# A change to a kernel

A Trainium2 kernel in raw Bass. Each change is traced through the code before it is run; then its result is given, and at the end why.

## The inputs

From the reference program:

~~~python
D_MODEL = 1024
BATCH = 1
SEQ = 256
DEPTH = 2
HEAD_DIM = 64
N_HEADS = D_MODEL // HEAD_DIM
SB_HEADS = N_HEADS // 2
NSA_HEADS = N_HEADS - SB_HEADS
NSA_KV_GROUPS = 2
FOX_HEADS = N_HEADS
CMP_LEN = 32
CMP_STRIDE = 16
SEL_LEN = 64
SEL_TOP = 16
WINDOW = 512
N_BRANCH = 3
Q_BLOCK = 128
ROPE_THETA = 500000.0
ROT_DIM = HEAD_DIM // 4
D_FF = 256 * ((8 * D_MODEL // 3 + 255) // 256)
CONV_WIDTH = 3
NORM_EPS = 1e-6
N_EVEN = (DEPTH + 1) // 2
N_ODD = DEPTH // 2
SB_W = SB_HEADS * HEAD_DIM
NSA_QW = NSA_HEADS * HEAD_DIM
NSA_KVW = NSA_KV_GROUPS * HEAD_DIM
EVEN_SPLITS = (SB_W, SB_W, SB_W, NSA_QW) + (NSA_KVW,) * 6 + (NSA_HEADS * N_BRANCH,)
EVEN_IN = sum(EVEN_SPLITS)
FOX_W = FOX_HEADS * HEAD_DIM
ODD_SPLITS = (FOX_W, FOX_W, FOX_W, FOX_HEADS)
ODD_IN = sum(ODD_SPLITS)
N_A_LAYERS = DEPTH // 2
N_B_LAYERS = DEPTH - N_A_LAYERS
D_FF_2 = 2816
A_HEADS = 8
A_KEY_DIM = 128
A_VAL_DIM = D_MODEL // A_HEADS
A_FORGET_DIM = A_HEADS * A_KEY_DIM
A_CHUNK = 64
B_GROUPS = 3
def setup_inputs(seed=0):
    out = dict(first_inputs(seed))
    for name, value in second_inputs(seed + 1).items():
        if name != "x":
            out[name + "_2"] = value
    return out
def setup_inputs(seed=0):
    import zlib
    import numpy as np
    out = dict(_drawn_inputs(seed))
    spreads = {}
    factors = {'ev_cmp_pos_k': 8.0, 'ffn_conv_b': 3.286, 'k_gain_2': 4.075, 'b_q_gain_2': 3.897}
    for name, (base, spread) in spreads.items():
        noise = np.random.default_rng([zlib.crc32(name.encode()), seed]).standard_normal(out[name].shape)
        drawn = base * np.exp(spread * noise) if base else spread * noise
        out[name] = jnp.asarray(drawn.astype(out[name].dtype))
    for name, factor in factors.items():
        out[name] = (out[name] * factor).astype(out[name].dtype)
    return out
~~~

## The kernel

This version passes the check below. Parts that the changes do not touch are left out, as marked.

~~~python
import math
from contextlib import ExitStack
import numpy as np
import concourse.bass as bass
from concourse import mybir
P = 128
T = 256
D = 1024
KT = D // P
DFF = 2816
CW = 256
NJ = DFF // CW
# ... lines 13 to 15 left out
DH = 64
# ... lines 17 to 30 left out
def constants():
    c = {}
    idx = np.arange(P)
# ... lines 34 to 55 left out
    st = (idx[:, None] < idx[None, :])
    one = np.ones((P, P), bool)
    keep = np.concatenate([st, one, st], 1)
    c["sb_negkeep"] = np.where(keep, -1.0, 0.0).astype(np.float32)
    c["sb_bias"] = np.where(keep, 0.0, NEG).astype(np.float32)
    c["suffix"] = (idx[:, None] >= idx[None, :]).astype(np.float32)
    tpos = (np.arange(2)[None, :, None] * P + idx[:, None, None])
    ok = (np.arange(N_CMP) * 16 + 31)[None, None, :] <= tpos
    c["cmp_bias"] = np.where(ok, 0.0, NEG).astype(np.float32).reshape(P, 2 * N_CMP)
    c["cmp_keep"] = ok.astype(np.float32).reshape(P, 2 * N_CMP)
    lv = [np.eye(P, dtype=bool)]
    for b in (64, 32, 16, 8, 4, 2, 1):
        s, t = idx[:, None] // b, idx[None, :] // b
# ... lines 69 to 79 stand in the diff
    msk = np.zeros((16, 3, 384), np.float32)
    for g, (w, dil) in enumerate(((128, 1), (512, 4), (2048, 16))):
        okd = (dist >= 0) & (dist <= w) & (dist % dil == 0)
        dd = np.clip(dist, 0, w).astype(np.int32)
        large = 16 + (np.log(np.maximum(dd, 1) / 16) / math.log(2048 / 16) * 16).astype(np.int32)
        bucket = np.where(dd < 16, dd, np.minimum(large, 31))
        hot[bucket[okd], g, u[okd]] = 1.0
        msk[:, g, :] = np.where(okd, 0.0, NEG)[None, :]
    c["hot"] = hot.reshape(32, 3 * 384)
    c["rel_mask"] = msk.reshape(16, 3 * 384)
    packed = {"ident": c["ident"]}
# ... lines 91 to 99 left out
BLOCK_CONSTS = {
    "even": ("causal", "cmp_bias", "cmp_keep", "cos", "sin", "rot", "dup", "rotdup", "sb_bias", "sb_negkeep",
             "suffix"),
    "fox": ("causal",), "hgrn": ("level",), "kv": ("block64",), "dilated": ("block64",),
}
def build(nc, A, out, plan=PLAN):
    ctx = ExitStack()
    with ctx:
        names = [0]
        def sb(name, shape, dt=F32):
            return ctx.enter_context(nc.sbuf_tensor(name, shape, dt))
        def sem(name):
            return ctx.enter_context(nc.semaphore(name))
        ring = [sb(f"ring{i}", [P, 2048]) for i in range(RING)]
        x = sb("x", [P, KT, T])
        hi = [sb(f"hi{i}", [P, 2048], F32R) for i in range(RING)]
# ... lines 116 to 123 stand in the diff
        convv = sb("convv", [P, 2, CONV_ROWS])
        eps_c, one_c = sb("eps_c", [P, 1]), sb("one_c", [P, 1])
        mean_d = sb("mean_d", [P, P])
        zero16 = sb("zero16", [1, P], BF16)
        ident = sb("ident", [P, P])
        bank = [ctx.enter_context(nc.psum_tensor(f"bank{i}", [P, 512], F32)) for i in range(8)]
        arena = sb("arena", [P, ARENA])
        top = [0]
        def take(*shape, at=None):
            n = int(np.prod(shape))
            o = top[0] if at is None else at
            top[0] = o + n
            assert top[0] <= ARENA, top[0]
            v = arena[:, o:o + n]
            if len(shape) == 2:
                return v.rearrange("p (a b) -> p a b", a=shape[0])
            if len(shape) == 3:
                return v.rearrange("p (a b c) -> p a b c", a=shape[0], b=shape[1])
            return v
# ... lines 143 to 159 left out
        lo_ok = {"V": sem("lo_ok_v"), "P": sem("lo_ok_p")}
        xh_new = sem("xh_new")
        gh_ok = sem("gh_ok")
        chunk_mul = sem("chunk_mul")
# ... lines 164 to 183 left out
        def cols(w, c0, n=CW):
            return ("cols", w, c0, n)
        W = {
            "ev_in": A["ev_w_in"], "ev_out": A["ev_w_out"], "od_in": A["od_w_in"], "od_out": A["od_w_out"],
            "hg_in": A["a_w_in_2"], "hg_out": A["a_w_out_2"], "kv": A["w_kv_2"], "dq": A["b_w_q_2"],
            "do": A["b_w_o_2"],
        }
        ffn_in = {"conv0": A["ffn_w_in"][0], "conv1": A["ffn_w_in"][1]}
        ffn_out = {"conv0": A["ffn_w_out"][0], "conv1": A["ffn_w_out"][1]}
        for i in range(4):
            ffn_in[f"glu{i}"] = A["ffn_w_in_2"][i // 2, i % 2]
            ffn_out[f"glu{i}"] = A["ffn_w_out_2"][i // 2, i % 2]
# ... lines 196 to 202 stand in the diff
            "kv": [cols("kv", CW * c) for c in range(24)],
            "dilated": [cols("dq", CW * c) for c in range(12)] + [cols("do", CW * c) for c in range(4)],
            "final": [],
        }
        info = {}
        n_chunk = n_y = n_x = n_ff = n_st = n_xg = n_sq = 0
        def prep(block, y):
            nonlocal n_x, n_st, n_xg, n_sq
# ... lines 211 to 270 left out
        def split_hi(act, n, it=0):
            act.wait_ge(chunk_in[n % RING], 16 * (n // RING + 1) + 16 * (CHUNKS_TURN // RING) * it)
            if n >= RING:
                act.wait_ge(chunk_mul, n - RING + 1 + CHUNKS_TURN * it)
            nc.scalar.activation(hi[n % RING][:, 0:words[n]], ring[n % RING][:, 0:words[n]], ACT.Copy).then_inc(hi_ok, 1)
        def split_lo(eng, ns, n, it=0):
            eng.wait_ge(hi_ok, n + 1 + CHUNKS_TURN * it)
            w = words[n]
            ns.tensor_tensor(lo[n % RING][:, 0:w], ring[n % RING][:, 0:w], hi[n % RING][:, 0:w].bitcast(F32),
                             ALU.subtract).then_inc(lo_ok[lo_by[n]], 1)
        def hi_until(act, n):
            while done_hi[0] <= min(n, total_chunks - 1):
                split_hi(act, done_hi[0])
                done_hi[0] += 1
        def lo_until(dve, n):
            while done_lo[0] <= min(n, total_chunks - 1):
                if lo_by[done_lo[0]] == "V":
                    split_lo(dve, nc.vector, done_lo[0])
                done_lo[0] += 1
        def alpha(b):
            return 0.5 if b.startswith("glu") else 1.0
        before = {plan[i + 1] if i + 1 < len(plan) else "end": plan[i] for i in range(len(plan))}
        def slot(n, width=CW, of=None):
            return (ring if of is None else of)[n % RING][:, 0:KT * width].rearrange("p (k n) -> p k n", k=KT)
        def product(out_, lh, ll, rh, rl, start, stop, **kw):
            nc.tensor.matmul(out_, lh, rh, start=start, stop=False, **kw)
            nc.tensor.matmul(out_, lh, rl, start=False, stop=False, **kw)
            return nc.tensor.matmul(out_, ll, rh, start=False, stop=stop, **kw)
        class Soft:
            def __init__(self, tag, units, ns, att, pt, nm, rr, copies):
                self.units, self.ns, self.att, self.pt, self.nm, self.rr = units, ns, att, pt, nm, rr
                self.lag = 3 if ns == 1 else 2
                self.nr = len(att)
                self.copies = copies
                self.before = {"pe": {}, "dve": {}, "act": {}}
                self.qk = sem(tag + "_qk")
                self.masked = sem(tag + "_masked")
                self.max = sem(tag + "_max")
                self.exp = sem(tag + "_exp")
                self.rec = sem(tag + "_rec")
                self.p = sem(tag + "_p")
                self.turned = sem(tag + "_turned")
                self.ptok = sem(tag + "_pt")
                self.pv = sem(tag + "_pv")
                self.oh = sem(tag + "_oh")
                self.o = sem(tag + "_o")
        def soft_pe(pe, s):
            U, ns = len(s.units), s.ns
            def pv(w):
                u, g = divmod(w, ns)
                un = s.units[u]
                ob, pb = bank[6 + un["pair"] % 2], un["pb"]
                pe.wait_ge(s.ptok, w + 1)
                if un["first"] and pb == 0 and g == 0 and un["pair"] >= 2:
                    pe.wait_ge(s.o, un["pair"] - 1)
# ... lines 326 to 332 left out
                nc.tensor.matmul(ob[pb:pb + DH, P:T], sub["v"][1], q[:, T:384], start=False,
                                 stop=un["last"] and g == ns - 1, skip_group_check=True).then_inc(s.pv, 1)
            for i in range(U + s.lag):
                if i in s.before["pe"]:
                    s.before["pe"][i](pe)
                if i < U:
                    if s.units[i].get("ready") is not None:
                        pe.wait_ge(*s.units[i]["ready"])
                    for g in range(ns):
# ... lines 342 to 346 left out
                        cum = s.units[i].get("cum")
# ... lines 348 to 356 left out
                if j >= 0:
                    pe.wait_ge(s.p, j + 1)
                    for g in range(ns):
# ... lines 360 to 362 left out
                        B = bank[3 + w % 2]
# ... lines 364 to 366 left out
                        nc.tensor.transpose(B[:, T:384], e[:, P:T], ident[:, :]).then_inc(s.turned, 1)
# ... lines 368 to 370 left out
        def soft_dve(dve, s):
            U, ns = len(s.units), s.ns
            nrec = [0]
            def weights(u):
                un = s.units[u]
                dve.wait_ge(s.exp, u + 1)
                r = s.rr[:, u % 4, 2:4]
                nc.vector.reciprocal(r, s.rr[:, u % 4, 0:2]).then_inc(s.rec, 1)
                nrec[0] += 1
                dve.wait_ge(s.rec, nrec[0])
                if un.get("gate") is not None:
                    nc.vector.tensor_tensor(r, r, un["gate"], ALU.mult).then_inc(s.rec, 1)
                    nrec[0] += 1
                    dve.wait_ge(s.rec, nrec[0])
                e = s.att[u % s.nr]
                nc.vector.tensor_scalar(e[:, :, 0:T], e[:, :, 0:T], s.rr[:, u % 4, 3:4], None, ALU.mult)
                nc.vector.tensor_scalar(e[:, :, T:384], e[:, :, T:384], s.rr[:, u % 4, 2:3], None,
                                        ALU.mult).then_inc(s.p, 1)
            def pair_low(u):
                if u >= 0 and s.units[u]["last"] and s.units[u]["pb"] == DH:
                    pair = s.units[u]["pair"]
                    dve.wait_ge(s.oh, pair + 1)
                    h, l, src = s.copies(pair, bank[6 + pair % 2][:, 0:T])
                    nc.vector.tensor_tensor(l, src, h.bitcast(F32), ALU.subtract).then_inc(s.o, 1)
            for i in range(U + 1):
                if i in s.before["dve"]:
                    s.before["dve"][i](dve)
                if i >= s.lag + 2:
                    pair_low(i - s.lag - 2)
                if i < U:
                    un = s.units[i]
                    if i >= s.nr:
                        dve.wait_ge(s.turned, ns * (i - s.nr + 1))
                    e = s.att[i % s.nr]
                    if un.get("wait") is not None:
                        dve.wait_ge(*un["wait"])
                    for g in range(ns):
# ... lines 408 to 412 left out
                            nc.vector.scalar_tensor_tensor(e[:, g, 0:T], S[:, 0:T], un["cq"][1], add[:, 0:T],
                                                           ALU.add, ALU.add)
                            nc.vector.scalar_tensor_tensor(e[:, g, T:384], S[:, T:384], un["cq"][0], add[:, T:384],
                                                           ALU.add, ALU.add).then_inc(s.masked, 1)
                        else:
                            nc.vector.tensor_tensor(e[:, g, :], S[:, 0:384], add, ALU.add).then_inc(s.masked, 1)
                    dve.wait_ge(s.masked, (i + 1) * ns)
                    nm = s.nm[:, i % 4, :]
                    nc.vector.tensor_reduce(nm[:, 1:2], e[:, :, 0:T], AXXY, ALU.max, negate=True)
                    nc.vector.tensor_reduce(nm[:, 0:1], e[:, :, T:384], AXXY, ALU.max, negate=True).then_inc(s.max, 1)
                if i >= 1:
                    weights(i - 1)
            for u in range(U - 1 - s.lag, U):
                pair_low(u)
        def soft_act(act, s):
            U, ns = len(s.units), s.ns
            def pair_out(u):
                un = s.units[u]
                if un["last"] and un["pb"] == DH:
                    act.wait_ge(s.pv, ns * (u + 1))
                    h, _, src = s.copies(un["pair"], bank[6 + un["pair"] % 2][:, 0:T])
                    nc.scalar.activation(h, src, ACT.Copy).then_inc(s.oh, 1)
            for i in range(U + s.lag):
                if i in s.before["act"]:
                    s.before["act"][i](act)
                u = i - 1
                if 0 <= u < U:
                    act.wait_ge(s.max, u + 1)
                    e = s.att[u % s.nr]
                    nc.scalar.activation(e[:, :, 0:T], e[:, :, 0:T], ACT.Exp, bias=s.nm[:, u % 4, 1:2],
                                         accum_out=s.rr[:, u % 4, 1:2])
                    nc.scalar.activation(e[:, :, T:384], e[:, :, T:384], ACT.Exp, bias=s.nm[:, u % 4, 0:1],
                                         accum_out=s.rr[:, u % 4, 0:1]).then_inc(s.exp, 1)
# ... lines 446 to 448 left out
                if j >= 0:
                    for g in range(ns):
                        w = j * ns + g
                        act.wait_ge(s.turned, w + 1)
                        if w >= 3:
                            act.wait_ge(s.pv, w - 2)
                        nc.scalar.activation(s.pt[w % 3], bank[3 + w % 2][:, 0:384], ACT.Copy).then_inc(s.ptok, 1)
# ... lines 456 to 463 left out
        def pe_chunk(pe, n, B, mode, width=CW, first=None, tiles=None):
            wait_split(pe, n)
            wh, wl = slot(n, width, hi), slot(n, width, lo)
            last = None
            if mode == "fm":
                for e in range(0, width, P):
                    m = min(P, width - e)
                    for k in range(KT):
                        if first is not None and e == 0 and k % 2 == 0:
                            pe.wait_ge(xg_new, first + k // 2 + 1)
                        if tiles is not None and e == 0:
                            tiles(k)
                        last = product(B[0:m, (e // P) * T:(e // P + 1) * T], wh[:, k, e:e + m], wl[:, k, e:e + m],
                                       xh[:, k, :], xl[:, k, :], k == 0, k == KT - 1)
            elif mode == "tm":
                for t in range(2):
                    tt = slice(t * P, (t + 1) * P)
                    for k in range(KT):
                        last = product(B[:, t * CW:t * CW + width], xh[:, k, tt], xl[:, k, tt], wh[:, k, :], wl[:, k, :],
                                       k == 0, k == KT - 1)
            last.then_inc(chunk_mul, 1)
        def pe_residual(pe, b, n0, tiles):
            for i in range(4):
                pe_chunk(pe, n0 + i, bank[4 + i], "fm", tiles=tiles if i == 0 else None)
        def first_xg(b):
            return info[b]["prep"]["xg0"]
        def ff_in(pe, j, par, n, F, first, it=None):
            if first is None:
                pe.wait_ge(ff_read, 2 * (F + j))
            for h in range(2):
                wait_split(pe, n + h, it)
                wh, wl = slot(n + h, of=hi), slot(n + h, of=lo)
                B = bank[2 * par + h]
# ... lines 497 to 503 left out
                last.then_inc(chunk_mul, 1)
        def ff_out(pe, j, par, n, F, it=None, tail=False):
# ... lines 506 to 516 left out
            last.then_inc(chunk_mul, 1)
# ... lines 518 to 537 left out
        def dve_ff_step(dve, b, j, par, F, first, conv, it=None):
# ... lines 539 to 545 left out
            rs2 = rs_b[:, :].unsqueeze(1).broadcast_to([P, 2, T])
            dve.wait_ge(chunk_mul, c_of)
            ga = bank[2 * par][:, :].rearrange("p (e t) -> p e t", e=2)
            ub = bank[2 * par + 1][:, :].rearrange("p (e t) -> p e t", e=2)
            dst = ff_a[:, par, :, 2:2 + T] if conv is not None else ff_c[:, par, :, :]
            nc.vector.tensor_tensor(dst, ga, rs2, ALU.mult).then_inc(ff_read, 1)
            nc.vector.tensor_tensor(ff_b[:, par, :, :], ub, rs2, ALU.mult).then_inc(ff_read, 1)
# ... lines 553 to 576 left out
            nc.vector.tensor_tensor(ff_g[:, par, :, :], ff_s[:, par, :, :], ff_b[:, par, :, :],
                                    ALU.mult).then_inc(ff_prod, 1)
            dve.wait_ge(gh_ok, F + j + 1)
            nc.vector.tensor_tensor(gl[:, par, :, :], ff_g[:, par, :, :], gh[:, par, :, :].bitcast(F32),
                                    ALU.subtract).then_inc(ff_act, 1)
# ... lines 582 to 706 left out
        def make_even():
            top[0] = 0
            SQ, SK, NQ = take(4, T), take(4, T), take(4, T)
            KD = take(4, T)
            KRAW, KCR = take(2, T), take(16)
            KCV = take(2, T)
# ... lines 713 to 723 left out
            LK, AZ = take(8, 384), take(8, 384)
            top[0] = m0
            att = [take(1, 384) for _ in range(6)]
            pt = [take(384) for _ in range(3)]
            NM, RR = take(4, 2), take(4, 4)
# ... lines 729 to 734 left out
            pj_fm, pj_tm = sem("ev_fm"), sem("ev_tm")
# ... lines 736 to 757 left out
            units = []
            for h in range(8):
                g, pb = h // 4, (h % 2) * DH
                for br in range(2):
                    un = {"pair": h // 2, "pb": pb, "first": br == 0, "last": br == 1,
# ... lines 763 to 769 left out
            soft = Soft("nsa", units, 1, att, pt, NM, RR,
# ... lines 771 to 775 left out
            def pe_part(pe):
                for c in range(12):
# ... lines 778 to 784 left out
                    B = bank[c % 4]
# ... lines 786 to 823 left out
                def sb_scores(h):
                    pb = (h % 2) * DH
                    k, q, B = SK[pb:pb + DH, h // 2, :], SQ[pb:pb + DH, h // 2, :], bank[h]
# ... lines 827 to 846 left out
                for i, h in enumerate(sb_heads):
                    pe.wait_ge(lk_ok, i + 1)
                    B, L = bank[h], LK[:, h, :]
# ... lines 850 to 855 left out
                for i, h in enumerate(sb_heads):
                    pb = (h % 2) * DH
                    pe.wait_ge(a_ok, i + 1)
                    O, L = bank[h - h % 2][pb:pb + DH, :], LK[:, h, :]
# ... lines 860 to 864 left out
                for h in range(8):
                    pb = (h % 2) * DH
# ... lines 867 to 880 left out
                pe_residual(pe, "even", n0 + 12, lambda k: pe.wait_ge(soft.o, k - 3) if k >= 4 else None)
            def dve_part(dve):
                dve.wait_ge(const_in, 16)
                nc.vector.memset(ONES[:, :], 1.0).then_inc(ones_ok, 1)
                def rs2(n=2):
                    return rs_b[:, :].unsqueeze(1).broadcast_to([P, n, T])
                for c in range(11):
# ... lines 888 to 890 left out
                    dve.wait_ge(chunk_mul, n0 + c + 1)
                    B = bank[c % 4][:, :].rearrange("p (e t) -> p e t", e=2)
                    if c in (0, 1, 6, 7):
                        dst, s = (SQ if c < 2 else NQ)[:, 2 * (c % 2):2 * (c % 2) + 2, :], DH ** -0.5
                    elif c < 4:
                        dst, s = SK[:, 2 * (c - 2):2 * (c - 2) + 2, :], 1.0
                    elif c == 8:
                        dst, s = KCV, 1.0
                    else:
                        nc.vector.tensor_tensor(KRAW[:, c - 9, :], B[:, 0, :], rs_b[:, :], ALU.mult).then_inc(pj_fm, 1)
                        continue
                    nc.vector.scalar_tensor_tensor(dst, B, s, rs2(), ALU.mult, ALU.mult).then_inc(pj_fm, 1)
# ... lines 903 to 907 left out
                dve.wait_ge(pj_fm, 7)
# ... lines 909 to 918 left out
                for i, (src, buf, n, g) in enumerate(ropes):
# ... lines 920 to 925 left out
                    nc.vector.tensor_tensor(t, bank[i % 4][:, 0:n], sin, ALU.mult).then_inc(rope, 1)
                    nc.vector.tensor_tensor(buf, src if g is None else bank[i % 4][:, T:T + n], cos,
                                            ALU.mult).then_inc(rope, 1)
                    dve.wait_ge(rope, 3 * i + 2)
                    nc.vector.tensor_tensor(buf, buf, t, ALU.add).then_inc(rope, 1)
                for i, h in enumerate(sb_heads):
# ... lines 932 to 935 left out
                    nc.vector.tensor_tensor(LK[:, h, :], LK[:, h, :], C["sb_negkeep"][:, :], ALU.mult).then_inc(lk_ok, 1)
# ... lines 937 to 946 left out
                for i, p in enumerate(h // 2 for h in sb_heads[::2]):
                    dve.wait_ge(sb_o, i + 1)
                    nc.vector.tensor_tensor(xl[:, p, :], bank[2 * p][:, 0:T], xh[:, p, :].bitcast(F32),
                                            ALU.subtract).then_inc(sb_ol, 1)
# ... lines 951 to 968 left out
                nc.vector.tensor_tensor(cp, cs, CM[:, :].unsqueeze(2).broadcast_to([P, 16, N_CMP]),
                                        ALU.mult).then_inc(c_p, 1)
                soft_dve(dve, soft)
            def act_part(act):
                act.dma_start(consts, A["consts_even"]).then_inc(const_in, 16)
# ... lines 974 to 978 left out
                for i in range(2):
                    act.dma_start(PE_[32 * i:32 * i + 32, :], A["cmp_pos"][:, i * P:(i + 1) * P]).then_inc(cmp_in, 16)
                act.wait_ge(rs_new, info["even"]["st"])
                for c in (4, 5, 9, 10, 11):
                    hi_until(act, n0 + c + 2)
                    act.wait_ge(chunk_mul, n0 + c + 1)
# ... lines 985 to 994 left out
                    last.then_inc(pj_tm, 1)
                hi_until(act, n0 + 14)
                for i, h in enumerate(sb_heads):
                    act.wait_ge(z_mm, i + 1)
                    nc.scalar.activation(AZ[:, h, :], bank[h][:, 0:384], ACT.Abs).then_inc(z_abs, 1)
                    if i % 4 == 3:
                        act.wait_ge(z_abs, i + 1)
                        half = AZ[:, h - 3:h + 1, :]
                        nc.scalar.activation(half, half, ACT.Exp, scale=-1.0).then_inc(z_exp, 1)
# ... lines 1004 to 1010 left out
                for i, p in enumerate(h // 2 for h in sb_heads[::2]):
                    act.wait_ge(sb_pv, 2 * i + 2)
                    nc.scalar.activation(xh[:, p, :], bank[2 * p][:, 0:T], ACT.Copy).then_inc(sb_o, 1)
                act.wait_ge(c_v, 3)
                cs = CS[:, :, 0:N_CMP]
                nc.scalar.activation(cs, cs, ACT.Exp).then_inc(c_e, 1)
                act.wait_ge(c_t, 1)
                for i in range(4):
                    nc.scalar.activation(PTC[0:N_CMP, 2 * i:2 * i + 2, :], bank[i][0:N_CMP, :].rearrange(
                        "p (h t) -> p h t", h=2), ACT.Copy).then_inc(c_pt, 1)
                soft_act(act, soft)
            return {"pe": pe_part, "dve": dve_part, "act": act_part}
# ... lines 1023 to 1069 stand in the diff
                dve.wait_ge(chunk_mul, n0 + 1)
                dve.wait_ge(small_in, 16 * 3)
# ... lines 1072 to 1102 stand in the diff
                act.wait_ge(f_lin, 1)
                nc.scalar.activation(AB[0:16, :], LF[0:16, :], ACT.Abs).then_inc(f_abs, 1)
                act.wait_ge(f_abs, 1)
                nc.scalar.activation(AB[0:16, :], AB[0:16, :], ACT.Exp, scale=-1.0).then_inc(f_abs, 1)
# ... lines 1107 to 1122 stand in the diff
            LV = [take(8, T) for _ in range(2)]
            V = take(2, D)
            SA, SBt = take(8, T), take(8, P)
            LB, OML = take(8), take(8)
            OSQ, RN, OT = FP, LV[0], LV[1]
            consts, C, const_in = block_consts("hgrn")
            mean_e = take(P)
            mean_ok = sem("hg_mean_ok")
            pj_fm, pj_tm = sem("hg_fm"), sem("hg_tm")
            lb_d, lb_s, lb_o = sem("hg_lb_d"), sem("hg_lb_s"), sem("hg_lb_o")
            sig, gate, lnf, silu, cum = sem("hg_sig"), sem("hg_gate"), sem("hg_ln"), sem("hg_silu"), sem("hg_cum")
# ... lines 1134 to 1146 left out
            def level_pe(pe, l):
# ... lines 1148 to 1153 left out
                for i, (kind, lv, t, hh) in enumerate(by_level[l]):
# ... lines 1155 to 1157 left out
                    B = bank[4 + g % 3]
# ... lines 1159 to 1169 left out
            def pe_part(pe):
                done = 0
                for c in range(16):
                    if c == 2:
                        pe_stats(pe, "hgrn")
                    if c >= 4:
                        pe.wait_ge(pj_fm, min(c - 3, 12))
# ... lines 1177 to 1183 left out
                pe.wait_ge(pj_tm, 4)
# ... lines 1185 to 1198 left out
                pe_residual(pe, "hgrn", n0 + 16, lambda k: pe.wait_ge(o_l, k // 2 + 1))
            def dve_part(dve):
                rs2 = rs_b[:, :].unsqueeze(1).broadcast_to([P, 2, T])
                nc.vector.memset(mean_e[:, :], 1.0 / P).then_inc(mean_ok, 1)
                def evac(c):
                    lo_until(dve, n0 + c + 2)
                    dve.wait_ge(chunk_mul, n0 + c + 1)
                    B = bank[c % 4][:, :].rearrange("p (e t) -> p e t", e=2)
                    dst = (FP, Q, GG)[c // 4][:, 2 * (c % 4):2 * (c % 4) + 2, :]
                    nc.vector.tensor_tensor(dst, B, rs2, ALU.mult).then_inc(pj_fm, 1)
                nc.vector.tensor_tensor(LB[:, :], vecs[:, ROW_LB:ROW_LB + 8], vecs[:, ROW_LB + 8:ROW_LB + 16],
                                        ALU.subtract).then_inc(lb_d, 1)
                dve.wait_ge(lb_s, 1)
                nc.vector.tensor_scalar(OML[:, :], LB[:, :], -1.0, 1.0, ALU.mult, ALU.add).then_inc(lb_o, 1)
# ... lines 1213 to 1215 left out
                for hd in range(8):
# ... lines 1217 to 1219 left out
                    nc.vector.tensor_scalar(KK[:, hd, :], KK[:, hd, :], OML[:, hd:hd + 1], None,
                                            ALU.mult).then_inc(gate, 1)
# ... lines 1222 to 1224 left out
                for hd in range(8):
                    nc.vector.tensor_tensor_scan(FP[:, hd, :], one_c[:, :].broadcast_to([P, T]), SG[:, hd, :], 0.0, ALU.mult,
                                                 ALU.add).then_inc(cum, 1)
                dve.wait_ge(cum, 8)
                evac(8)
                def diff(l):
# ... lines 1231 to 1236 left out
                    nc.vector.tensor_tensor(lv[:, :, 0, :], ref, cv[:, :, 0, :], ALU.subtract).then_inc(d_k, 1)
                def keys(l):
# ... lines 1239 to 1242 left out
                    nc.vector.tensor_tensor(lv[:, :, 0, :], lv[:, :, 0, :], kv[:, :, 0, :], ALU.mult).then_inc(l_k, 1)
                def take_out(l):
                    for i, (kind, lv, t, hh) in enumerate(by_level[l]):
                        g = first_of[l] + i
                        dve.wait_ge(l_mm, g + 1)
                        B = bank[4 + g % 3][:, :].rearrange("p (h t) -> p h t", h=4)
                        hs = slice(4 * hh, 4 * hh + 4)
                        dst = SBt[:, hs, :] if t and kind != "cross" else SA[:, hs, 0:P]
# ... lines 1251 to 1270 left out
                def outputs_low(p):
                    dve.wait_ge(o_h, p + 1)
                    two = slice(2 * p, 2 * p + 2)
                    nc.vector.tensor_tensor(xl[:, two, :], OT[:, two, :], xh[:, two, :].bitcast(F32),
                                            ALU.subtract).then_inc(o_l, 1)
                for p in range(4):
                    dve.wait_ge(o_rn, 5 + p)
                    dst = OT[:, 2 * p:2 * p + 2, :]
# ... lines 1279 to 1286 left out
            def act_part(act):
# ... lines 1288 to 1327 left out
                for p in range(4):
                    act.wait_ge(o_rn, p + 1)
                    nc.scalar.activation(RN[:, 2 * p:2 * p + 2, :], RN[:, 2 * p:2 * p + 2, :], ACT.Exp,
                                         scale=-0.5).then_inc(o_rn, 1)
# ... lines 1332 to 1334 left out
            def pool_part(pool):
                for l in range(8):
                    b, buf = blocks[l], LV[l % 2]
                    cv = FP[:, :, :].rearrange("p h (n two b) -> p (h n) two b", two=2, b=b)
                    lv = buf[:, :, :].rearrange("p h (n two b) -> p (h n) two b", two=2, b=b)
                    qv = Q[:, :, :].rearrange("p h (n two b) -> p (h n) two b", two=2, b=b)
                    ref = cv[:, :, 1, 0:1].broadcast_to([P, 8 * T // (2 * b), b])
                    pool.wait_ge(cum, 8)
                    if l >= 2:
                        pool.wait_ge(l_mm, first_of[l])
                    nc.gpsimd.tensor_tensor(lv[:, :, 1, :], cv[:, :, 1, :], ref, ALU.subtract).then_inc(d_q, 1)
                    pool.wait_ge(silu, 4)
                    pool.wait_ge(l_e, l + 1)
                    nc.gpsimd.tensor_tensor(lv[:, :, 1, :], lv[:, :, 1, :], qv[:, :, 1, :], ALU.mult).then_inc(l_q, 1)
# ... lines 1349 to 1351 left out
        def make_head_norm(tag, dst, gain, tmp_sq, tmp_r, block_c, reverse=False):
# ... lines 1353 to 1363 left out
            def pe_part(pe):
# ... lines 1365 to 1378 left out
            def dve_part(dve):
                rs2 = rs_b[:, :].unsqueeze(1).broadcast_to([P, 2, T])
                for c in range(12):
                    lo_until(dve, n0 + c + 2)
                    dve.wait_ge(chunk_mul, n0 + c + 1)
                    B = bank[c % 4][:, :].rearrange("p (e t) -> p e t", e=2)
                    d2, r2 = dst[:, 2 * c:2 * c + 2, :], rs2
                    if reverse:
                        d2, B, r2 = turned_round(d2), *(v.rearrange("p e (a b) -> p e a b", a=2) for v in (B, rs2))
# ... lines 1388 to 1400 left out
            def act_part(act):
# ... lines 1402 to 1413 left out
        def make_kv():
# ... lines 1415 to 1420 left out
            small_in, rel_mm, rel_ok, v_ok = sem("kv_small_in"), sem("kv_rel_mm"), sem("kv_rel_ok"), sem("kv_v")
            def pe_part(pe):
# ... lines 1423 to 1441 left out
            def dve_part(dve):
# ... lines 1443 to 1452 left out
            def act_part(act):
                act.dma_start(HOT[0:32, :, :], A["hot"].rearrange("b (g u) -> b g u", g=3)).then_inc(small_in, 16)
                act.dma_start(RM[0:16, :, :], A["rel_mask"].rearrange("b (g u) -> b g u", g=3)).then_inc(small_in, 16)
                act.dma_start(RB[0:32, :], A["rel_bias"]).then_inc(small_in, 16)
# ... lines 1457 to 1460 left out
                for c in range(12, 24):
                    hi_until(act, n0 + c + 2)
                    act.wait_ge(chunk_mul, n0 + c + 1)
# ... lines 1464 to 1472 left out
        def make_dilated():
# ... lines 1474 to 1483 left out
            pt = [take(384) for _ in range(3)]
            att = [take(3, 384), take(3, 384), att2]
            REL = [take(3, 384) for _ in range(2)]
            NM, RR, QG = take(4, 2), take(4, 4), take(3)
            def copies(p, y):
# ... lines 1489 to 1494 left out
            units = []
            for h in range(16):
                pb = (h % 2) * DH
# ... lines 1498 to 1502 left out
            soft = Soft("dil", units, 3, att, pt, NM, RR, copies)
# ... lines 1504 to 1512 left out
            def pe_part(pe):
# ... lines 1514 to 1516 left out
                pe_residual(pe, "dilated", n0 + 12, lambda k: pe.wait_ge(soft.o, k + 1))
            def dve_part(dve):
                nc.vector.tensor_scalar(QG[:, :], vecs[:, ROW_QG:ROW_QG + 3], DH ** -0.5, None, ALU.mult).then_inc(qg_ok, 1)
# ... lines 1520 to 1522 left out
            def act_part(act):
                act_n(act)
                soft_act(act, soft)
            def pool_part(pool):
                pool.wait_ge(rel_sent, 16)
                pool.wait_ge(s["lin"], 1)
                for h in range(16):
                    if h >= 2:
                        pool.wait_ge(soft.masked, 3 * (h - 1))
                    for lo, n, u0 in ((0, T, 0), (T, P, P)):
                        src = bass.AP(tensor=rel_rows.tensor, offset=h * 1152 + u0, ap=[[1, P], [384, 3], [1, n]])
                        pool.dma_start(REL[h % 2][:, :, lo:lo + n], src).then_inc(rel_in[h % 2], 16)
            return {"pe": pe_part, "dve": dve_part, "act": act_part, "pool": pool_part}
        makers = {"even": make_even, "fox": make_fox, "hgrn": make_hgrn, "kv": make_kv, "dilated": make_dilated}
        parts = {b: makers[b]() for b in plan if b in makers}
        block = ctx.enter_context(nc.Block())
        @block.sync
        def _(sp):
            sp.dma_start(ident[:, :], A["ident"]).then_inc(first_in, 16)
            sp.dma_start(vec_in[0:VEC_ROWS, 0, :], A["vec_rows"]).then_inc(first_in, 16)
            for l in range(2):
                sp.dma_start(vec_in[0:CONV_ROWS, 1 + l, :], A["conv_rows"][l]).then_inc(first_in, 16)
            sp.dma_start(x_rows, A["x"].rearrange("(a p) d -> p a d", p=P)).then_inc(x_tok, 16)
# ... lines 1546 to 1580 left out
        def _(act):
# ... lines 1582 to 1590 left out
            for t in range(2):
                for h in range(2):
                    act.wait_ge(vec_t, 4 + 2 * t + h)
                    nc.scalar.activation(sq[:, 4 * t + 2 * h:4 * t + 2 * h + 2, :], bank[2 * t + h][:, :].rearrange(
                        "p (e t) -> p e t", e=2), ACT.Copy).then_inc(sq_new, 1)
# ... lines 1596 to 1599 left out
        def _(pool):
            for b in plan:
                n = info[b]["c0"]
                if b in ffn_in:
                    with pool.Fori(0, LOOPED) as i:
                        for s in range(2):
                            split_lo(pool, nc.gpsimd, n + 4 + 3 * s, i)
                    for c in range(n + 4 + CHUNKS_TURN * LOOPED, n + 3 * NJ):
# ... lines 1608 to 1617 stand in the diff
            pe.wait_ge(first_in, 16 * 4)
            for l in range(3):
                rows = VEC_ROWS if l == 0 else CONV_ROWS
                last = nc.tensor.transpose(bank[l][:, 0:rows], vec_in[0:rows, l, :], ident[0:rows, 0:rows])
                last.then_inc(vec_t, 1)
            pe.wait_ge(x_tok, 16)
            for b in range(4):
                for e in range(2):
                    for t in range(2):
                        d = 2 * b + e
                        last = nc.tensor.transpose(bank[4 + b][:, e * T + t * P:e * T + (t + 1) * P],
                                                   x_rows[:, t, d * P:(d + 1) * P], ident[:, :])
# ... lines 1630 to 1647 left out
        def _(dve):
            nc.vector.memset(one_c[:, :], 1.0).then_inc(ff_read, 2)
            nc.vector.memset(eps_c[:, :], EPS).then_inc(const_set, 1)
            nc.vector.memset(mean_d[:, :], 1.0 / D).then_inc(const_set, 1)
# ... lines 1652 to 1703 left out
~~~

## The check

Each version is built for the chip and then run in the instruction-level simulator with its race detector on. The run must end, and the outputs must be finite and agree with the reference within bounds. A version can fail by a data race, a semaphore race, a deadlock, NaN or inf, wrong values, a read of memory that it has not written, or a refusal by the build. The simulator fills memory that was never written with NaN and refuses most reads of bytes that still belong to an earlier tile.

## Change 1, to the kernel above

~~~diff
--- before.py
+++ after.py
@@ -69,11 +69,11 @@
         lv.append((s % 2 == 0) & (t == s + 1))
     c["level"] = np.stack(lv, 1).astype(np.float32).reshape(P, 8 * P)
     c["block64"] = ((idx[:, None] // DH == idx[None, :] // DH) / np.float32(DH)).astype(np.float32)
-    sel = np.zeros((P, 16, P), np.float32)
+    sel = np.zeros((48, 16, P), np.float32)
     sel[np.arange(16), np.arange(16)] = -1.0
-    sel[DH + np.arange(16), np.arange(16)] = -1.0
-    c["selneg"] = sel.reshape(P, 16 * P)
-    c["dup16"] = (idx[None, :] % DH == idx[:16, None]).astype(np.float32)
+    sel[32 + np.arange(16), np.arange(16)] = -1.0
+    c["selneg"] = sel.reshape(48, 16 * P)
+    c["dup16"] = (idx[None, :48] % 32 == idx[:16, None]).astype(np.float32)
     u = np.arange(384)
     dist = 255 - u
     hot = np.zeros((32, 3, 384), np.float32)
@@ -116,8 +116,9 @@
         lo = [sb(f"lo{i}", [P, 2048], F32R) for i in range(RING)]
         xh = sb("xh", [P, KT, T], F32R)
         xl = sb("xl", [P, KT, T], F32R)
-        gh = sb("gh", [P, 2, 2, T], F32R)
-        gl = sb("gl", [P, 2, 2, T], F32R)
+        gg = sb("gg", [P, 2, 2, 2, T], F32R)
+        gh, gl = gg[:, 0], gg[:, 1]
+        cum_r = sb("cum_r", [P, T], F32R)
         rs_b = sb("rs_b", [P, T])
         std_c, rs_c = sb("std_c", [P, 2]), sb("rs_c", [P, 2])
         vecs = sb("vecs", [P, VEC_ROWS])
@@ -196,7 +197,7 @@
         streams = {
             "even": [cols("ev_in", CW * c) for c in range(11)] + [cols("ev_in", 2816, 24)]
             + [cols("ev_out", CW * c) for c in range(4)],
-            "fox": [cols("od_in", 3072, 16)] + [cols("od_in", CW * c) for c in range(12)]
+            "fox": [cols("od_in", 3072, 16)] + [cols("od_in", D * m + CW * g) for g in range(4) for m in range(3)]
             + [cols("od_out", CW * c) for c in range(4)],
             "hgrn": [cols("hg_in", c0 + CW * c) for c0 in (D, 0, 3 * D, 2 * D) for c in range(4)]
             + [cols("hg_out", CW * c) for c in range(4)],
@@ -1023,47 +1024,96 @@
         def make_fox():
             top[0] = 0
             Q, KF, V = take(8, T), take(8, T), take(2, D)
-            SEL, CUM2, CQ = take(2048), take(T), take(2, 16)
+            SEL_IN = take(2048)
+            sel_r = gg[:, :, :, :, :].rearrange("p a b c t -> p (a b c t)")
             LF, AB, CUM, BF = take(T), take(T), take(T), take(1)
-            D16 = take(P)
+            D16 = take(48)
             att = [take(1, 384) for _ in range(6)]
             pt = [take(384) for _ in range(3)]
             NM, RR = take(4, 2), take(4, 4)
             consts, C, const_in = block_consts("fox")
             pj_fm, pj_tm = sem("fx_fm"), sem("fx_tm")
-            small_in = sem("fx_small_in")
+            small_in, sel_ok = sem("fx_small_in"), sem("fx_sel_ok")
             f_lin, f_abs, f_log, f_cum = sem("fx_lin"), sem("fx_abs"), sem("fx_log"), sem("fx_cum")
-            cum_t, cum_ok = sem("fx_cum_t"), sem("fx_cum_ok")
+            cum_t, cum_hi, cum_ok = sem("fx_cum_t"), sem("fx_cum_hi"), sem("fx_cum_ok")
             n0 = info["fox"]["c0"]
+            rs2 = rs_b[:, :].unsqueeze(1).broadcast_to([P, 2, T])
             units = []
             for h in range(16):
                 pb = (h % 2) * DH
                 units.append({"pair": h // 2, "pb": pb, "first": True, "last": True,
-                              "cq": [CQ[:, t, h:h + 1] for t in range(2)],
-                              "cum": (SEL[pb:pb + DH, h * P:(h + 1) * P], CUM2[pb:pb + DH, :]),
+                              "cum": (sel_r[0:48, h * P:(h + 1) * P], cum_r[0:48, :]),
                               "subs": [{"q": Q[pb:pb + DH, h // 2, :], "k": KF[pb:pb + DH, h // 2, :],
                                         "v": [V[:, t, h * DH:(h + 1) * DH] for t in range(2)],
                                         "add": C["causal"][:, :]}]})
             soft = Soft("fox", units, 1, att, pt, NM, RR, lambda p, y: (xh[:, p, :], xl[:, p, :], y))
+            def group_of(c):
+                return divmod(c - 1, 3)
+            def chunk_at(i):
+                return 4 + 3 * (i // 4) + i % 4 if i < 12 and i % 4 < 3 else None
+            def pe_project(pe, c):
+                g, m = group_of(c - 1)
+                if m < 2:
+                    pe.wait_ge(pj_fm, 1 + 2 * g + m + 1)
+                else:
+                    pe.wait_ge(pj_tm, g + 1)
+                pe_chunk(pe, n0 + c, bank[5], "tm" if group_of(c)[1] == 2 else "fm")
+            def dve_project(dve, c, B):
+                g, m = group_of(c)
+                dve.wait_ge(chunk_mul, n0 + c + 1)
+                dst, scale = (Q, DH ** -0.5) if m == 0 else (KF, 1.0)
+                nc.vector.scalar_tensor_tensor(dst[:, 2 * g:2 * g + 2, :], B[:, :].rearrange("p (e t) -> p e t", e=2),
+                                               scale, rs2, ALU.mult, ALU.mult).then_inc(pj_fm, 1)
+            def act_project(act, c, B):
+                g = group_of(c)[0]
+                act.wait_ge(chunk_mul, n0 + c + 1)
+                for t in range(2):
+                    last = nc.scalar.activation(V[:, t, g * CW:(g + 1) * CW], B[:, t * CW:(t + 1) * CW],
+                                                ACT.Copy, scale=rs_c[:, t:t + 1])
+                last.then_inc(pj_tm, 1)
+            def pe_between(i):
+                def run(pe):
+                    g = i // 4
+                    if i % 4 == 0:
+                        pe.wait_ge(pj_fm, 3 + 2 * g)
+                        pe.wait_ge(pj_tm, 1 + g)
+                    if chunk_at(i) is not None:
+                        pe_project(pe, chunk_at(i))
+                return run
+            def dve_between(i):
+                def run(dve):
+                    c = chunk_at(i)
+                    if c is not None:
+                        lo_until(dve, n0 + c + 2)
+                        if group_of(c)[1] < 2:
+                            dve_project(dve, c, bank[5])
+                    elif i == 12:
+                        lo_until(dve, n0 + 15)
+                return run
+            def act_between(i):
+                def run(act):
+                    c = chunk_at(i)
+                    if c is not None:
+                        hi_until(act, n0 + c + 2)
+                        if group_of(c)[1] == 2:
+                            act_project(act, c, bank[5])
+                    elif i == 12:
+                        hi_until(act, n0 + 15)
+                return run
+            soft.before["pe"] = {i: pe_between(i) for i in range(16)}
+            soft.before["dve"] = {i: dve_between(i) for i in range(13)}
+            soft.before["act"] = {i: act_between(i) for i in range(13)}
             def pe_part(pe):
-                for c in range(13):
+                for c in range(4):
                     if c == 2:
                         pe_stats(pe, "fox")
-                    if c >= 4:
-                        pe.wait_ge(pj_fm, min(c - 3, 9))
-                        if c - 4 >= 9:
-                            pe.wait_ge(pj_tm, c - 12)
-                    pe_chunk(pe, n0 + c, bank[c % 4], "tm" if c >= 9 else "fm", 16 if c == 0 else CW,
+                    pe_chunk(pe, n0 + c, bank[c], "tm" if c == 3 else "fm", 16 if c == 0 else CW,
                              first_xg("fox") if c == 0 else None)
                 pe.wait_ge(f_cum, 1)
                 pe.wait_ge(small_in, 16 * 3)
-                nc.tensor.matmul(bank[4][:, 0:T], D16[0:16, :], CUM[0:16, :], start=True, stop=True).then_inc(cum_t, 1)
-                for t in range(2):
-                    last = nc.tensor.transpose(bank[5][:, t * 16:(t + 1) * 16], CUM[0:16, t * P:(t + 1) * P],
-                                               ident[0:16, 0:16])
-                last.then_inc(cum_t, 1)
-                pe.wait_ge(cum_ok, 2)
-                pe.wait_ge(pj_tm, 4)
+                nc.tensor.matmul(bank[4][0:48, 0:T], D16[0:16, :], CUM[0:16, :], start=True, stop=True).then_inc(cum_t, 1)
+                pe.wait_ge(cum_ok, 1)
+                pe.wait_ge(sel_ok, 1)
                 soft_pe(pe, soft)
                 pe_residual(pe, "fox", n0 + 13, lambda k: pe.wait_ge(soft.o, k + 1))
             def dve_part(dve):
@@ -1072,31 +1122,25 @@
                 nc.vector.tensor_tensor(LF[0:16, :], bank[0][0:16, 0:T], rs_b[0:16, :], ALU.mult).then_inc(pj_fm, 1)
                 dve.wait_ge(pj_fm, 1)
                 nc.vector.tensor_scalar(LF[0:16, :], LF[0:16, :], BF[0:16, :], None, ALU.add).then_inc(f_lin, 1)
-                rs2 = rs_b[:, :].unsqueeze(1).broadcast_to([P, 2, T])
-                for c in range(1, 9):
-                    lo_until(dve, n0 + c + 2)
-                    dve.wait_ge(chunk_mul, n0 + c + 1)
-                    B = bank[c % 4][:, :].rearrange("p (e t) -> p e t", e=2)
-                    i = c - 1
-                    dst, s = (Q[:, 2 * i:2 * i + 2, :], DH ** -0.5) if i < 4 else (KF[:, 2 * i - 8:2 * i - 6, :], 1.0)
-                    nc.vector.scalar_tensor_tensor(dst, B, s, rs2, ALU.mult, ALU.mult).then_inc(pj_fm, 1)
-                lo_until(dve, n0 + 15)
+                lo_until(dve, n0 + 3)
+                dve_project(dve, 1, bank[1])
                 dve.wait_ge(f_abs, 3)
                 nc.vector.scalar_tensor_tensor(LF[0:16, :], LF[0:16, :], 0.0, AB[0:16, :], ALU.min,
                                                ALU.subtract).then_inc(f_log, 1)
                 dve.wait_ge(f_log, 1)
                 nc.vector.tensor_tensor_scan(CUM[0:16, :], one_c[0:16, :].broadcast_to([16, T]), LF[0:16, :], 0.0, ALU.mult,
                                              ALU.add).then_inc(f_cum, 1)
-                dve.wait_ge(cum_t, 1)
-                nc.vector.tensor_copy(CUM2[:, :], bank[4][:, 0:T]).then_inc(cum_ok, 1)
-                dve.wait_ge(cum_t, 2)
-                nc.vector.tensor_copy(CQ[:, :, :], bank[5][:, 0:32].rearrange("p (t h) -> p t h", t=2)).then_inc(cum_ok, 1)
-                dve.wait_ge(cum_ok, 2)
+                lo_until(dve, n0 + 4)
+                dve_project(dve, 2, bank[2])
+                lo_until(dve, n0 + 5)
+                dve.wait_ge(cum_hi, 1)
+                nc.vector.tensor_tensor(cum_r[32:48, :], bank[4][32:48, 0:T], cum_r[32:48, :].bitcast(F32),
+                                        ALU.subtract).then_inc(cum_ok, 1)
                 dve.wait_ge(const_in, 16)
                 soft_dve(dve, soft)
             def act_part(act):
                 act.dma_start(consts, A["consts_fox"]).then_inc(const_in, 16)
-                act.dma_start(SEL[:, :], A["selneg"]).then_inc(small_in, 16)
+                act.dma_start(SEL_IN[0:48, :], A["selneg"]).then_inc(small_in, 16)
                 act.dma_start(BF[0:16, :], A["b_f"]).then_inc(small_in, 16)
                 act.dma_start(D16[0:16, :], A["dup16"]).then_inc(small_in, 16)
                 hi_until(act, n0 + 3)
@@ -1107,16 +1151,16 @@
                 act.wait_ge(f_abs, 2)
                 nc.scalar.activation(AB[0:16, :], AB[0:16, :], ACT.Ln, bias=one_c[0:16, :]).then_inc(f_abs, 1)
                 act.wait_ge(rs_new, info["fox"]["st"])
-                for c in range(9, 13):
-                    hi_until(act, n0 + c + 2)
-                    act.wait_ge(chunk_mul, n0 + c + 1)
-                    for t in range(2):
-                        last = nc.scalar.activation(V[:, t, (c - 9) * CW:(c - 8) * CW], bank[c % 4][:, t * CW:(t + 1) * CW],
-                                                    ACT.Copy, scale=rs_c[:, t:t + 1])
-                    last.then_inc(pj_tm, 1)
-                hi_until(act, n0 + 15)
+                hi_until(act, n0 + 5)
+                act_project(act, 3, bank[3])
+                act.wait_ge(cum_t, 1)
+                nc.scalar.activation(cum_r[0:48, :], bank[4][0:48, 0:T], ACT.Copy).then_inc(cum_hi, 1)
                 soft_act(act, soft)
-            return {"pe": pe_part, "dve": dve_part, "act": act_part}
+            def pool_part(pool):
+                pool.wait_ge(small_in, 16 * 3)
+                pool.wait_ge(chunk_mul, n0)
+                nc.gpsimd.tensor_copy(sel_r[0:48, :], SEL_IN[0:48, :]).then_inc(sel_ok, 1)
+            return {"pe": pe_part, "dve": dve_part, "act": act_part, "pool": pool_part}
         def make_hgrn():
             top[0] = 0
             FP, SG, KK, Q, GG = (take(8, T) for _ in range(5))
@@ -1608,10 +1652,12 @@
                         if lo_by[c] == "P":
                             split_lo(pool, nc.gpsimd, c)
                 elif b in parts:
+                    if b == "fox":
+                        parts[b]["pool"](pool)
                     for c in range(n, n + len(streams[b])):
                         if lo_by[c] == "P":
                             split_lo(pool, nc.gpsimd, c)
-                    if "pool" in parts[b]:
+                    if b != "fox" and "pool" in parts[b]:
                         parts[b]["pool"](pool)
         @block.tensor
         def _(pe):
~~~

### Trace

1. Hunks in the diff's order:
   - `selneg` becomes [48, 2048], with -1 at rows 0-15 and 32-47; `dup16` becomes [16, 48].
   - `gh` and `gl` become halves of one F32R buffer `gg`; `cum_r` [P, 256] F32R is new.
   - The fox stream is interleaved as Q, K, V per group of four heads, as chunks 1-12.
   - `make_fox`: SEL becomes `SEL_IN`, copied to `sel_r` (a view of `gg`). CUM2 and CQ go, and the units lose `cq`. Hooks in `soft.before` run chunks 4-12 inside the attention loop through bank 5.
   - `pe_part`, `dve_part` and `act_part` project only chunks 0-3 before the attention; cum is split into hi and lo rows.
   - Pool gets a fox part, called before its `split_lo` work.

2. Constants. `dup16` column m is hot where m % 32 is below 16, so bank 4 rows 0-15 and 32-47 hold cum and rows 16-31 hold zero. ACT writes `cum_r[0:48, :]` as the rounded hi part. DVE then replaces rows 32-47 with `bank[4][32:48, 0:T]` minus the hi part. The 48 selector rows therefore sum to -(hi + lo). Rows 16-31 are written as zero and selected with zero. The DVE operands all start at partition 32, in one quadrant. This closes.

3. Does dropping `cq` change the result? It was one value per query, added to every key of that row. The row maximum is subtracted before Exp and the row is normalised, so the value cancels. The branch test is among the left-out lines; the printed `else` adds only the mask. This closes as far as printed.

4. `gg` reuse. Pool does `pool.wait_ge(chunk_mul, n0)` before writing `sel_r`. By then every earlier chunk is multiplied, the last `ff_out` included, so `gh` and `gl` are no longer read. `small_in` at 48 covers the load of `SEL_IN[0:48, :]`. PE waits `sel_ok`. ACT issues those loads at the head of its fox part, and no earlier block needs Pool's fox work, so there is no cycle here.

5. Chunk counts. `chunk_at` gives i = 0, 1, 2 → 4, 5, 6; i = 4, 5, 6 → 7, 8, 9; i = 8, 9, 10 → 10, 11, 12. `pe_project` calls `group_of(c - 1)`, which names the preceding chunk.
   - c = 4: (0, 2), so `pj_tm` >= 1, given by chunk 3.
   - c = 5: (1, 0), so `pj_fm` >= 4. The gate row gives 1, chunks 1 and 2 give 2 and 3, chunk 4 gives 4.
   - c = 6: (1, 1), so `pj_fm` >= 5, from chunk 5.
   - c = 12: (3, 1), so `pj_fm` >= 9, from chunk 11.

   The head waits at i = 4, 8, 12 ask `pj_fm` 5, 7, 9 and `pj_tm` 2, 3, 4, which are the totals after each group. Bank 5 is emptied before each new write. The counts close.

6. Early banks. At i = 0 PE waits `pj_fm` >= 3 and `pj_tm` >= 1, so banks 0-3 have been read. Bank 4 is read by ACT, then by DVE after `cum_hi`; PE waits `cum_ok`. The score bank lines (342-346) are left out, so whether scores also use bank 5 cannot be settled. The cum matmul now sits on row group 0 while an odd head's q and k start at partition 64, in a shared accumulation bank. The Trainium skill's PSUM page says different row tiles may not write one bank at the same time. The matmul lines (348-356) are left out, so this stays a possible fault only.

7. Who reads and writes the projection input now? `pe_chunk` reads `xh[:, k, :]` and `xl[:, k, :]` for k = 0..7 in mode "fm", and `xh[:, k, tt]` and `xl[:, k, tt]` in mode "tm". Every chunk 4-12 therefore reads all eight slices of both buffers.

   The attention writes its outputs to the same buffers: `lambda p, y: (xh[:, p, :], xl[:, p, :], y)`. `soft_act`'s `pair_out` does `act.wait_ge(s.pv, ns * (u + 1))` and then `nc.scalar.activation(h, src, ACT.Copy)` with h = `xh[:, pair, :]`. `pair_low` subtracts into `xl[:, pair, :]`.

   In the old code `soft_pe` began after chunk 12, so every projection read came first. Now chunks 4-12 are inside that loop.

8. When does pair 0 finish? It ends at unit 1 (`last`, pb = 64). The printed DVE loop has lag 3 and calls `pair_low(i - 5)`, so `pair_low(1)` runs at i = 6. It waits `s.oh` >= 1 and writes `xl[:, 0, :]` before unit 6 is masked. `oh` comes after ACT writes `xh[:, 0, :]`, which needs only `pv` >= 2. Chunks 10, 11 and 12 are multiplied at PE i = 8, 9, 10, and chunk 9 at i = 6.

   DVE's hook at i = 8 calls `dve_project(dve, 10, bank[5])`, after its i = 6 `pair_low(1)`. The loop therefore replaces slice 0 before chunk 10 is evacuated.

9. Does any wait protect the input? `pe_project` waits only `pj_fm` or `pj_tm`, then `wait_split` for the weights. `pair_out` waits `pv` of its own unit and no later chunk's `chunk_mul`. `pair_low` waits `oh` only. None of the hooks adds a wait that orders pair 0's writes against chunk 9's reads.

   Take chunk 9 (tm, i = 6). It waits `pj_fm` >= 7, given by DVE's evacuation of chunk 8 at DVE i = 5, before `pair_low(1)`. Its hi part is split by ACT as early as the i = 4 hook (`hi_until` for c = 7 reaches n0 + 9). So PE may read `xh[:, 0, :]` and `xl[:, 0, :]` for chunk 9 while ACT and DVE write those slices. The `s.o` wait comes only at pair 2 (`s.o >= 1` in `pv(4)`), whose transpose is three trips after scores i = 4, so not before i = 7. It cannot order chunk 9 behind the writes.

   Could a hidden line order them? Correct use would need the writes held until after chunk 12, at i = 10. DVE's `pair_low(1)` stands printed at i = 6, and its chunk 10 evacuation follows at i = 8, so such a wait would stop the loop.

10. Consequence on values: even where a later wait orders the write first, chunks 10-12 would multiply attention output in slice 0 instead of normalised input, spoiling heads 12-15. Wrong values follow on every schedule, but the unordered access at chunk 9 comes earlier and the race detector is on.

11. Remaining: the residual after the loop uses banks 4-7. Bank 5's last reader, chunk 12, is covered by `pj_tm` >= 4 at i = 12. `hi_until` and `lo_until` to n0 + 15 at i = 12 come after chunk 12's multiply was issued. Nothing here stops the loop.

12. Forecast: the arithmetic, the counts and the `gg` reuse hold. The fault is `xh` and `xl` serving as projection input and attention output at once. ACT's and DVE's pair 0 writes are not ordered against PE's chunk 9 reads. The first report expected is a data race on `xh` or `xl`; wrong values rank second, and the row-tile concern third.

Verdict before the run: it fails with a data race (chance of passing: 3 in 100).

### Result

The version failed with a data race.

~~~text
PsumBankConflict: PSUM bank conflict (core 0): PE WRITE(bank1) and the earlier PE WRITE(bank1) both use PSUM bank 1, partitions 0-31, and nothing orders them: the earlier instruction is PE instruction #3056 and engine PE is only synchronized with PE instructions through #3003. PSUM collision: two Tensor Engine matmuls from different row tiles (stationary operands at SBUF partitions 64 and 0, tiling mode 64x128) write the same PSUM bank quadrant (partitions 0-127 and 0-127) without ordering. The PE array runs different row tiles of one tiling mode concurrently; on trn2 this is NRT error 1004 (PSUM_COLLISION) at 4 or more fp32 columns per matmul and silently wrong sums at 1-2 columns.
Prior Instruction I-5636 :  PE Matmult out=[dt.float32@bank1_set:[[512, 128], [1, 256]]] in=[dt.float32@arena_set+1626112:[[25376, 64], [1, 256]], dt.float32@arena_set+1624192:[[25376, 64], [1, 128]]] start_tensor_calc=True stop_tensor_calc=False tile_size=(64, 128) tile_position=(64, 0) 
Current Instruction I-5637 :  PE Matmult out=[dt.float32@bank1_set:[[512, 128], [1, 256]]] in=[dt.float32r@cum_r_set:[[256, 48], [1, 256]], dt.float32r@gg_set+128:[[2048, 48], [1, 128]]] start_tensor_calc=False stop_tensor_calc=True tile_size=(64, 128) tile_position=(0, 0) 
~~~

## Trying a fix

Step 6 suspected this fault: #3056 adds cum_r and gg rows from partition 0 into bank 1 behind a score at partition 64. Odd heads need cum rows at 64. Steps 7-9 found the xh/xl overwrite behind it; outputs need staging until chunk 12 is multiplied.

~~~diff
--- before.py
+++ after.py
@@ -70,9 +70,9 @@
     c["level"] = np.stack(lv, 1).astype(np.float32).reshape(P, 8 * P)
     c["block64"] = ((idx[:, None] // DH == idx[None, :] // DH) / np.float32(DH)).astype(np.float32)
-    sel = np.zeros((48, 16, P), np.float32)
-    sel[np.arange(16), np.arange(16)] = -1.0
-    sel[32 + np.arange(16), np.arange(16)] = -1.0
-    c["selneg"] = sel.reshape(48, 16 * P)
-    c["dup16"] = (idx[None, :48] % 32 == idx[:16, None]).astype(np.float32)
+    sel = np.zeros((112, 16, P), np.float32)
+    for r0 in (0, 32, 64, 96):
+        sel[r0 + np.arange(16), np.arange(16)] = -1.0
+    c["selneg"] = sel.reshape(112, 16 * P)
+    c["dup16"] = (idx[None, :112] % 32 == idx[:16, None]).astype(np.float32)
     u = np.arange(384)
     dist = 255 - u
@@ -304,4 +304,5 @@
                 self.nr = len(att)
                 self.copies = copies
+                self.staged = False
                 self.before = {"pe": {}, "dve": {}, "act": {}}
                 self.qk = sem(tag + "_qk")
@@ -389,5 +390,5 @@
                                         ALU.mult).then_inc(s.p, 1)
             def pair_low(u):
-                if u >= 0 and s.units[u]["last"] and s.units[u]["pb"] == DH:
+                if not s.staged and u >= 0 and s.units[u]["last"] and s.units[u]["pb"] == DH:
                     pair = s.units[u]["pair"]
                     dve.wait_ge(s.oh, pair + 1)
@@ -433,5 +434,5 @@
                     act.wait_ge(s.pv, ns * (u + 1))
                     h, _, src = s.copies(un["pair"], bank[6 + un["pair"] % 2][:, 0:T])
-                    nc.scalar.activation(h, src, ACT.Copy).then_inc(s.oh, 1)
+                    nc.scalar.activation(h, src, ACT.Copy).then_inc(s.o if s.staged else s.oh, 1)
             for i in range(U + s.lag):
                 if i in s.before["act"]:
@@ -1026,7 +1027,8 @@
             Q, KF, V = take(8, T), take(8, T), take(2, D)
             SEL_IN = take(2048)
+            OUT = SEL_IN.rearrange("p (a b) -> p a b", a=8)
             sel_r = gg[:, :, :, :, :].rearrange("p a b c t -> p (a b c t)")
             LF, AB, CUM, BF = take(T), take(T), take(T), take(1)
-            D16 = take(48)
+            D16 = take(112)
             att = [take(1, 384) for _ in range(6)]
             pt = [take(384) for _ in range(3)]
@@ -1035,4 +1037,5 @@
             pj_fm, pj_tm = sem("fx_fm"), sem("fx_tm")
             small_in, sel_ok = sem("fx_small_in"), sem("fx_sel_ok")
+            out_l = sem("fx_out_l")
             f_lin, f_abs, f_log, f_cum = sem("fx_lin"), sem("fx_abs"), sem("fx_log"), sem("fx_cum")
             cum_t, cum_hi, cum_ok = sem("fx_cum_t"), sem("fx_cum_hi"), sem("fx_cum_ok")
@@ -1043,9 +1046,10 @@
                 pb = (h % 2) * DH
                 units.append({"pair": h // 2, "pb": pb, "first": True, "last": True,
-                              "cum": (sel_r[0:48, h * P:(h + 1) * P], cum_r[0:48, :]),
+                              "cum": (sel_r[pb:pb + 48, h * P:(h + 1) * P], cum_r[pb:pb + 48, :]),
                               "subs": [{"q": Q[pb:pb + DH, h // 2, :], "k": KF[pb:pb + DH, h // 2, :],
                                         "v": [V[:, t, h * DH:(h + 1) * DH] for t in range(2)],
                                         "add": C["causal"][:, :]}]})
-            soft = Soft("fox", units, 1, att, pt, NM, RR, lambda p, y: (xh[:, p, :], xl[:, p, :], y))
+            soft = Soft("fox", units, 1, att, pt, NM, RR, lambda p, y: (OUT[:, p, :], None, y))
+            soft.staged = True
             def group_of(c):
                 return divmod(c - 1, 3)
@@ -1112,9 +1116,9 @@
                 pe.wait_ge(f_cum, 1)
                 pe.wait_ge(small_in, 16 * 3)
-                nc.tensor.matmul(bank[4][0:48, 0:T], D16[0:16, :], CUM[0:16, :], start=True, stop=True).then_inc(cum_t, 1)
-                pe.wait_ge(cum_ok, 1)
+                nc.tensor.matmul(bank[4][0:112, 0:T], D16[0:16, :], CUM[0:16, :], start=True, stop=True).then_inc(cum_t, 1)
+                pe.wait_ge(cum_ok, 2)
                 pe.wait_ge(sel_ok, 1)
                 soft_pe(pe, soft)
-                pe_residual(pe, "fox", n0 + 13, lambda k: pe.wait_ge(soft.o, k + 1))
+                pe_residual(pe, "fox", n0 + 13, lambda k: pe.wait_ge(out_l, k + 1))
             def dve_part(dve):
                 dve.wait_ge(chunk_mul, n0 + 1)
@@ -1135,11 +1139,16 @@
                 lo_until(dve, n0 + 5)
                 dve.wait_ge(cum_hi, 1)
-                nc.vector.tensor_tensor(cum_r[32:48, :], bank[4][32:48, 0:T], cum_r[32:48, :].bitcast(F32),
-                                        ALU.subtract).then_inc(cum_ok, 1)
+                for r0 in (32, 96):
+                    nc.vector.tensor_tensor(cum_r[r0:r0 + 16, :], bank[4][r0:r0 + 16, 0:T],
+                                            cum_r[r0:r0 + 16, :].bitcast(F32), ALU.subtract).then_inc(cum_ok, 1)
                 dve.wait_ge(const_in, 16)
                 soft_dve(dve, soft)
+                for p in range(8):
+                    dve.wait_ge(soft.oh, p + 1)
+                    nc.vector.tensor_tensor(xl[:, p, :], OUT[:, p, :], xh[:, p, :].bitcast(F32),
+                                            ALU.subtract).then_inc(out_l, 1)
             def act_part(act):
                 act.dma_start(consts, A["consts_fox"]).then_inc(const_in, 16)
-                act.dma_start(SEL_IN[0:48, :], A["selneg"]).then_inc(small_in, 16)
+                act.dma_start(SEL_IN[0:112, :], A["selneg"]).then_inc(small_in, 16)
                 act.dma_start(BF[0:16, :], A["b_f"]).then_inc(small_in, 16)
                 act.dma_start(D16[0:16, :], A["dup16"]).then_inc(small_in, 16)
@@ -1155,10 +1164,14 @@
                 act_project(act, 3, bank[3])
                 act.wait_ge(cum_t, 1)
-                nc.scalar.activation(cum_r[0:48, :], bank[4][0:48, 0:T], ACT.Copy).then_inc(cum_hi, 1)
+                nc.scalar.activation(cum_r[0:112, :], bank[4][0:112, 0:T], ACT.Copy).then_inc(cum_hi, 1)
                 soft_act(act, soft)
+                act.wait_ge(chunk_mul, n0 + 13)
+                for p in range(8):
+                    act.wait_ge(soft.o, p + 1)
+                    nc.scalar.activation(xh[:, p, :], OUT[:, p, :], ACT.Copy).then_inc(soft.oh, 1)
             def pool_part(pool):
                 pool.wait_ge(small_in, 16 * 3)
                 pool.wait_ge(chunk_mul, n0)
-                nc.gpsimd.tensor_copy(sel_r[0:48, :], SEL_IN[0:48, :]).then_inc(sel_ok, 1)
+                nc.gpsimd.tensor_copy(sel_r[0:112, :], SEL_IN[0:112, :]).then_inc(sel_ok, 1)
             return {"pe": pe_part, "dve": dve_part, "act": act_part, "pool": pool_part}
         def make_hgrn():
~~~

Odd heads now take both products from partition 64, even heads from 0. OUT reuses SEL_IN, read before sel_ok, and ACT refills xh only after chunk 12; PE waits out_l for the residual. D16 grows to 112 words, below the original 128. The main risks are a left-out line that handles the pair outputs or banks differently, a further hidden ordering fault in the hooks, and a left-out fixed shape of a constant. Chance of passing: 70 in 100.

The patched version passed the check.

The pass confirms that the reported row-tile pair is gone and that no fault hidden behind it fails the check; the patched version was not run on a chip. Both faults are cured. The try's "#3056 adds cum_r and gg rows" is false: #3056 is the earlier instruction, the score. All eight pairs now wait for the loop's end before their hi/lo split, which gives up that overlap. No run tested staging alone.

## Why change 1 failed

The rule is that two different row tiles of one tiling mode may not write one quadrant of a PSUM bank without ordering; the message and the Trainium skill's PSUM page state it. The original lines `SEL[pb:pb + DH, ...]` and `CUM2[pb:pb + DH, :]` kept each cum product in its score's row tile.

A chip would be harmed: the page measured error 1004 at four or more fp32 columns per matmul, and 256 are written here.

The second fault has its own rule: a buffer that later projections still read may not take outputs until their last read.

The trace in hindsight. It forecast the right kind of failure from the wrong first cause. Step 6 named the true pair but, resting on left-out lines, kept it "a possible fault only".

Step 12's order of reports is false: "a data race on `xh` or `xl`" was not reported first, and "the row-tile concern third" came first. Step 10's "the unordered access at chunk 9 comes earlier" holds against the wrong values, but unit 1 comes earlier still: chunk 9 stands at i = 6, unit 1 at i = 1. Step 10's "chunks 10-12" is certain from the printed lines only for 11 and 12, whose `pj_fm` waits of 8 and 9 follow `pair_low(1)`; chunk 10 waits `pj_tm` 3 and, at the head of i = 8, `pj_fm` 7.

No run reported the `xh`/`xl` fault: the first stopped before it, and the patched version lacks it. There `OUT` takes every pair's output, and ACT waits `chunk_mul` at `n0 + 13` before it writes `xh`. Bank 5's projections inside the loop and the dropped `cq` stay.

To carry over. When an extra matmul that accumulates into a score bank gets new operand partitions and has the scores' tiling mode, check that its row tile matches the one used for q and k in every head, odd heads included, or that a wait or an explicit drain orders the two writes. Also check that input buffers reused for outputs have no projection still to read them when projections move into the loop.
